# A change to a kernel

A Trainium2 kernel in raw Bass. Each change is traced through the code before it is run; then its result is given, and at the end why.

## The inputs

From the reference program:

~~~python
D_MODEL = 1024
BATCH = 1
SEQ = 256
DEPTH = 2
DEC_BATCH = 8
DEC_SEQ = 8
PAST_LEN = 2048
PAGE_SIZE = 128
N_A_LAYERS = DEPTH // 2
N_B_LAYERS = DEPTH - N_A_LAYERS
SSM_EXPAND = 2
D_INNER = SSM_EXPAND * D_MODEL
SSM_HEAD_DIM = 64
SSM_HEADS = D_INNER // SSM_HEAD_DIM
SSM_GROUPS = 8
SSM_HEADS_PER_GROUP = SSM_HEADS // SSM_GROUPS
D_STATE = 128
CONV_W = 4
CONV_DIM = D_INNER + 2 * SSM_GROUPS * D_STATE
IN_PROJ_DIM = D_INNER + CONV_DIM + SSM_HEADS
SSD_CHUNK = 128
HEAD_DIM = 64
DIL_PATTERNS = ((128, 1), (512, 4), (2048, 16))
N_DIL = len(DIL_PATTERNS)
HEADS_PER_BRANCH = D_MODEL // (2 * HEAD_DIM)
KV_PER_BRANCH = 2
Q_PER_KV = HEADS_PER_BRANCH // KV_PER_BRANCH
N_Q_HEADS = N_DIL * HEADS_PER_BRANCH
N_KV_HEADS = N_DIL * KV_PER_BRANCH
ATTN_OUT_DIM = HEADS_PER_BRANCH * HEAD_DIM
WIN_MAX = max(w for w, _ in DIL_PATTERNS)
WIN_BUF = min(WIN_MAX, PAST_LEN)
ROPE_DIM = HEAD_DIM // 4
ROPE_THETA = 500000.0
Q_BLOCK = 128
PEER_HEADS = 8
PEER_N_KEYS = 128
~~~

The reference program's inputs, by name, type and shape:

~~~text
x_prompt: float32 [1, 256, 1024]
x_sample: float32 [8, 8, 1024]
state_conv: float32 [1, 8, 3, 4096]
state_ssm: float32 [1, 8, 32, 64, 128]
cache_k: float32 [8, 2048, 6, 64]
cache_v: float32 [8, 2048, 6, 64]
p_prompt: float32 [2, 1, 256, 256]
p_sample: float32 [2, 8, 8, 256]
norm_mix: float32 [2, 1024]
norm_ffn: float32 [2, 1024]
norm_ple: float32 [2, 1024]
ssm_w_in: float32 [1, 1024, 6176]
ssm_conv_w: float32 [1, 4, 4096]
ssm_conv_b: float32 [1, 4096]
ssm_dt_bias: float32 [1, 32]
ssm_a_log: float32 [1, 32]
ssm_d: float32 [1, 32]
ssm_norm: float32 [1, 2048]
ssm_w_out: float32 [1, 2048, 1024]
kv_norm: float32 [1024]
w_kv: float32 [1024, 768]
k_norm: float32 [64]
w_q: float32 [1, 1024, 1536]
q_norm: float32 [1, 64]
w_o: float32 [1, 512, 1024]
peer_w_query: float32 [2, 1024, 2048]
peer_sub_keys: float32 [2, 2, 128, 128]
peer_u: float32 [2, 16384, 1024]
peer_v: float32 [2, 16384, 1024]
ple_w_proj: float32 [2, 256, 1024]
ple_w_gate: float32 [2, 1024, 1024]
~~~

## The kernel

This version passes the check below. Parts that the changes do not touch are left out, as marked.

~~~python
import numpy as np
import concourse.bass as bass
import concourse.mybir as mybir
from concourse.alu_op_type import AluOpType as ALU
from contextlib import ExitStack
ACT = mybir.ActivationFunctionType
AX = mybir.AxisListType
F32 = mybir.dt.float32
U32 = mybir.dt.uint32
I32 = mybir.dt.int32
D = 1024
KD = D // 128
NTOK = 320
ROWS = (128, 128, 64)
OFF = (0, 128, 256)
# ... lines 16 to 18 left out
D_INNER, CONV_DIM, HEADS, GROUPS, HG, HP, NS = 2048, 4096, 32, 8, 4, 64, 128
# ... lines 20 to 24 left out
EPS = 1e-6
# ... lines 26 to 29 left out
C_ID, C_TRI, C_STRICT, C_TRIS, C_STRICTS, C_ONES, C_BM, C_ID2, C_IOTA, C_END = 0, 128, 256, 384, 448, 512, 640, 648, 712, 728
# ... lines 31 to 86 left out
    def at(self, key):
        return self.sem, self.counts[key]
# ... lines 89 to 94 left out
def build(nc, I, O, counts):
# ... lines 96 to 98 left out
    with ctx:
        sb = lambda name, shape, dt=F32: ctx.enter_context(nc.sbuf_tensor(name, shape, dt))
# ... lines 101 to 107 left out
        cst = sb("cst", [128, C_END])
        h = sb("h", [128, 3, D])
        u = sb("u", [128, 3, D])
        uT = sb("uT", [128, 16, NTOK])
# ... lines 112 to 131 left out
        def claim(pe, key, hold=False):
            while turn[0] % NB in held:
                turn[0] += 1
            b = turn[0] % NB
            turn[0] += 1
            if hold:
                held.add(b)
            bank_uses[b] += 1
            jobs[key] = b, bank_uses[b]
            if bank_uses[b] > 1:
                pe.wait_ge(bank_free[b].sem, bank_uses[b] - 1)
            return banks[:, b, :]
        def full(key):
            return bank_full[jobs[key][0]].sem, 1
        def full_at(key):
            b, n = jobs.get(key, (0, 1))
            return bank_full[b].sem, n
        def filled(eng, key):
            eng.wait_ge(*full_at(key))
            return banks[:, jobs.get(key, (0, 1))[0], :]
        def free(key):
            return bank_free[jobs.get(key, (0, 1))[0]].sem, 1
        def freed(key):
            b, n = jobs.get(key, (0, 1))
            return bank_free[b].sem, n
        def advance(steps, n=None):
            for _ in steps if n is None else range(n):
                if n is not None:
                    next(steps, None)
        loads = []
        load_index = {}
        def plan_weight(key, matrix, row0, col0, cols, rows=512):
# ... lines 164 to 200 left out
        def load_weights(sp, upto):
            while load_sent[0] < upto:
                i = load_sent[0]
                if i >= NW:
                    sp.wait_ge(*full_at(last_user[i - NW]))
# ... lines 206 to 208 left out
        gvar, grstd, gnwt = (small[:, 32 + 24 * i:56 + 24 * i].rearrange("p (t g) -> p t g", t=3) for i in range(3))
        dt, da, dtmp, dtmp2, dtmp3 = (small[:, 104 + 96 * i:200 + 96 * i].rearrange("p (t g) -> p t g", t=3) for i in range(5))
# ... lines 211 to 214 left out
        ec = small[:, 968:1096].rearrange("p (k b) -> p k b", k=16)
        ngT = small[:, 1096:1112]
        z = area(0, 3, D_INNER)
        bcT = area(6144, 16, NTOK)
# ... lines 219 to 232 left out
        dec = area(T0 + 1024, 2, 512)
        xdt = area(T0 + 2048, 2, 256)
        xdtt = area(T0 + 2560, 2, 256)
        hT = area(T0 + 3072, 8, 256)
        yt = area(T0 + 5120, 2, 256)
        ctm = area(T0 + 5632, 2, 8, 64)
        bm = area(T0 + 6656, 8, 128)
        hfin = area(T0 + 7680, 2, 256)
# ... lines 241 to 244 left out
        h0T = wring[:, 2, :].rearrange("p (s b n) -> p s b n", s=2, b=8)
# ... lines 246 to 316 left out
        hfin_out = [signal(f"final_state_stored{i}") for i in range(2)]
# ... lines 318 to 333 left out
        act_done, dve_done, pool_done = signal("scalar_result"), signal("vector_result"), signal("pool_result")
        def stepper(eng, order):
            def s(ins, sig=None, key=None):
                sig = sig or order
                ins.then_inc(*sig.mark(key))
                eng.wait_ge(sig.sem, sig.n)
            def freeing(ins, key):
                ins.then_inc(*free(key))
                eng.wait_ge(*freed(key))
            return s, freeing
        def step_of(t, g):
            return t * GROUPS + g
# ... lines 346 to 349 left out
        def spread(ap, n):
            return ap.unsqueeze(2).to_broadcast([ap.shape[0], ap.shape[1], n])
# ... lines 352 to 370 left out
        def _(pe):
            def transposes(key, pieces):
                bank = claim(pe, key)
                for col, src in pieces:
                    r, c = src.shape[0], src.shape[-1]
                    mm = pe.transpose(bank[0:c, col:col + r], src, ident[0:r, 0:r])
                mm.then_inc(*full(key))
            def norm_transposes(key, tiles=ALL):
# ... lines 379 to 384 left out
                for t in tiles:
                    for half in range(2):
                        pe.wait_ge(*freed(("uT", key, t, half)))
            def project_block(key, n, kchunks, tiles=ALL):
                acc = {t: claim(pe, (key, n, t)) for t in tiles}
                for half in range(kchunks // 4):
                    w = weight(pe, (key, n, half), (key, n, tiles[-1]))
                    for t in tiles:
                        for k in range(4):
                            kk = half * 4 + k
                            mm = pe.matmul(acc[t][0:ROWS[t], 0:w.shape[2]], uT[:, kk, OFF[t]:OFF[t] + ROWS[t]], w[:, k, :],
                                           start=(kk == 0), stop=(kk == kchunks - 1))
                        if kk == kchunks - 1:
                            mm.then_inc(*full((key, n, t)))
# ... lines 399 to 401 left out
            pe.wait_ge(*cst_in.at("cst"))
# ... lines 403 to 409 left out
            for t in range(3):
                acc = claim(pe, ("dt", t))
                for k in range(KD):
                    mm = pe.matmul(acc[0:ROWS[t], 0:32], uT[:, k, OFF[t]:OFF[t] + ROWS[t]], w_dt[:, k, :],
                                   start=(k == 0), stop=(k == KD - 1))
                mm.then_inc(*full(("dt", t)))
# ... lines 416 to 422 left out
            for n in range(8):
                w = [weight(pe, ("xbc", n, half), ("xbc", 4 * n + 3)) for half in range(2)]
                for j in range(4):
                    acc = claim(pe, ("xbc", 4 * n + j))
                    for k in range(KD):
                        mm = pe.matmul(acc[:, 0:NTOK], w[k // 4][:, k % 4, j * 128:(j + 1) * 128], uT[:, k, :],
                                       start=(k == 0), stop=(k == KD - 1))
                    mm.then_inc(*full(("xbc", 4 * n + j)))
# ... lines 431 to 436 left out
            def sample_states(g):
# ... lines 438 to 444 left out
                for i in range(2):
                    for q in range(2):
                        pe.wait_ge(*freed(("h0T", 2 * g + i, q)))
                bank = claim(pe, ("inter", 2, g))
                for i in range(2):
                    for b in range(8):
                        mm = pe.matmul(bank[0:64, i * 128:(i + 1) * 128], ctm[:, g % 2, b, :], h0T[:, i, b, :],
                                       start=(b == 0), stop=(b == 7))
                mm.then_inc(*full(("inter", 2, g)))
                pe.wait_ge(*dve_done.at(("bm", g)))
                pe.wait_ge(*pool_done.at(("xdt", 2, g)))
                for i in range(2):
                    for q in range(2):
                        bank = claim(pe, ("hupd", 2 * g + i, q))
# ... lines 459 to 465 stand in the diff
                bank = claim(pe, ("seg", t, g))
                for j in range(4):
                    mm = pe.matmul(bank[0:R, j * R:(j + 1) * R], seg_l[0:R, x, j, 0:R], tri_of(t), start=True, stop=True)
                mm.then_inc(*full(("seg", t, g)))
                bank = claim(pe, ("cb", t, g))
                pe.matmul(bank[0:R, 0:R], bcT[:, g, tok], bcT[:, 8 + g, tok], start=True, stop=True)\
                  .then_inc(*full(("cb", t, g)))
                if t == 1:
                    pe.wait_ge(*freed(("state", 0, g)))
# ... lines 475 to 480 stand in the diff
                pe.wait_ge(*pool_done.at(("xdt", t, g)))
                bank = claim(pe, ("y", t, g))
                for j in range(4):
                    mm = pe.matmul(bank[0:R, j * 64:(j + 1) * 64], dec[0:R, x, j * R:(j + 1) * R],
                                   xdt[0:R, x, j * 64:(j + 1) * 64], start=True, stop=True)
                mm.then_inc(*full(("y", t, g)))
                if t < 2:
# ... lines 488 to 496 stand in the diff
            pe.wait_ge(*dve_done.at("da"))
            for b in (16 + 15,):
                pe.wait_ge(*dve_done.at(("silu", b)))
            for t in range(3):
                R = ROWS[t]
                bank = claim(pe, ("cum", t))
                pe.matmul(bank[0:R, 0:32], tri_of(t), da[0:R, t, :], start=True, stop=True)
# ... lines 504 to 521 stand in the diff
            project("out", 2, 16)
            def select(l, t, quads=range(4)):
                for q in quads:
                    bank = claim(pe, ("score", l, t, q))
                    if t < 2:
                        for j in range(4):
                            mm = pe.matmul(bank[:, j * 128:(j + 1) * 128], qT[:, 4 * q + j, OFF[t]:OFF[t] + 128],
                                           skT[:, j % 2, :], start=True, stop=True)
                    elif q < 2:
                        for hf in range(2):
                            for j in range(4):
                                mm = pe.matmul(bank[64 * hf:64 * hf + 64, j * 128:(j + 1) * 128],
                                               qT[:, 8 * hf + 4 * q + j, 256:320], skT[:, j % 2, :], start=True, stop=True)
                    else:
                        mm = pe.matmul(bank[0:64, 0:1], ident[:, 0:64], ident[:, 0:1], start=True, stop=True)
                    mm.then_inc(*full(("score", l, t, q)))
            def combine(l, t, beside=None):
# ... lines 539 to 543 left out
                def rounds(first, last):
                    with pe.Fori(first, last, 1) as i:
                        for d, k in enumerate(VPE):
                            pe.wait_ge(diag_made.sem, i * len(VPE) + (made + d + 1))
                            pe.wait_ge(gathered[k].sem, i * 16 + (base * 16 + 16))
                            for n in range(2):
                                mm = pe.matmul(acc[n][0:R, :], diag[:, d, 0:R], rows_buf[:, k, n * 512:(n + 1) * 512],
                                               start=False, stop=False, skip_group_check=True)
                            mm.then_inc(slot_free[k].sem, 1)
                in_rounds(t, rounds, beside)
                pe.wait_ge(*dve_done.at(("vsum", l, t)))
                for n in range(2):
                    pe.matmul(acc[n][0:R, :], ident if t < 2 else cst[:, C_ID2:C_ID2 + 64], u[:, t, n * 512:(n + 1) * 512],
                              start=False, stop=True).then_inc(*full(("peer", l, t, n)))
                held.clear()
            def ffn(l):
# ... lines 560 to 562 left out
                for n in range(4):
                    w = [weight(pe, (f"query{l}", n, half), ("q", l, 4 * n + 3)) for half in range(2)]
                    for j in range(4):
                        acc = claim(pe, ("q", l, 4 * n + j))
                        for k in range(KD):
                            mm = pe.matmul(acc[:, 0:NTOK], w[k // 4][:, k % 4, j * 128:(j + 1) * 128], uT[:, k, :],
                                           start=(k == 0), stop=(k == KD - 1))
                        mm.then_inc(*full(("q", l, 4 * n + j)))
                    if n == 0:
                        pe.wait_ge(*freed(("sk", l)))
                    else:
                        for b in range(4 * n - 4, 4 * n):
                            pe.wait_ge(*freed(("q", l, b)))
                        select(l, 0, [n - 1])
                for b in range(12, 16):
                    pe.wait_ge(*freed(("q", l, b)))
# ... lines 579 to 593 left out
            def embed(l, group):
# ... lines 595 to 599 left out
                for t in tiles:
                    pe.wait_ge(*freed(("pT", l, t)))
                yield
                for n in range(2):
                    w = weight(pe, (f"pproj{l}{group}", n, 0), (f"pproj{l}", n, tiles[-1]))
                    for t in tiles:
                        acc = claim(pe, (f"pproj{l}", n, t))
                        for k in range(2):
                            mm = pe.matmul(acc[0:ROWS[t], :], pT[:, k, OFF[t]:OFF[t] + ROWS[t]], w[:, k, :],
                                           start=(k == 0), stop=(k == 1))
                        mm.then_inc(*full((f"pproj{l}", n, t)))
                    project_block(f"pgate{l}{group}", n, KD, tiles)
                    yield
            def middle(group):
# ... lines 614 to 627 left out
                for t in tiles:
# ... lines 629 to 633 left out
                    for g in range(4):
                        pe.wait_ge(*freed(("qk", t, g)))
            ffn(0)
            def prompt_scores(t, hd):
                r, j = divmod(hd, 4)
                rows, K = slice(64 * r, 64 * r + 64), 128 * (t + 1)
                per = 3 if t == 0 else 2
                for c in range(t + 1):
                    bank = claim(pe, ("s", t, hd, c))
                    for g in range(c * per, min(3, (c + 1) * per)):
                        mm = pe.matmul(bank[:, (g - c * per) * K:(g - c * per + 1) * K], qkT[rows, 4 * g + j, OFF[t]:OFF[t] + 128],
                                       qkT[rows, 12 + g, 0:K], start=True, stop=True)
                    mm.then_inc(*full(("s", t, hd, c)))
            def prompt_values(t, hd):
                r, x, n = hd // 4, hd % 2, 3 * (t + 1)
                pe.wait_ge(*act_done.at(("p", t, hd)))
# ... lines 650 to 652 left out
                for c in range(t + 1):
                    pe.wait_ge(*freed(("pt", t, hd, c)))
                bank = claim(pe, ("o", t, hd))
                for b in range(n):
                    g, kb = divmod(b, t + 1)
                    mm = pe.matmul(bank[:, 0:64], pt[:, x, b, :], kvs[:, kb, 384 + (2 * g + r) * 64:448 + (2 * g + r) * 64],
                                   start=(b == 0), stop=(b == n - 1))
                mm.then_inc(*full(("o", t, hd)))
# ... lines 661 to 675 left out
            def sample_scores(p):
                for c in range(7):
                    pe.wait_ge(*freed(("kc", p, c)))
                for c in range(4):
                    bank = claim(pe, ("ss", p, c))
                    for b2 in range(2):
                        rows, q = slice(64 * b2, 64 * b2 + 64), qst[:, :, 2 * p + b2, :]
                        keys = kcT[:, 13 * b2 + 4 * c:13 * b2 + 4 * c + (4 if c < 3 else 1), :]
                        g = (1, 2, 2, 0)[c]
                        mm = pe.matmul(bank[rows, 0:128 * keys.shape[1]], q[:, g, :], keys, start=True, stop=True)
                        if c == 3:
                            for g in range(3):
                                mm = pe.matmul(bank[rows, 128 + 16 * g:144 + 16 * g], q[:, g, :],
                                               qkT[:, 12 + g, 256 + 16 * p:272 + 16 * p], start=True, stop=True)
                    mm.then_inc(*full(("ss", p, c)))
            def sample_values(p):
                pe.wait_ge(*act_done.at(("sp", p)))
# ... lines 693 to 697 left out
                for c in range(4):
                    pe.wait_ge(*freed(("spt", p, c)))
# ... lines 700 to 702 left out
                for b2 in range(2):
                    rows = slice(64 * b2, 64 * b2 + 64)
                    for b in range(13):
                        pe.matmul(bank[rows, 0:128], pts[:, b, rows], cache[:, p % 2, 1, 13 * b2 + b, :], start=(b == 0), stop=False)
                    for g in range(3):
                        mm = pe.matmul(bank[rows, 0:128], pts[0:16, 13 + g, rows], vnew[0:16, p, 128 * g:128 * g + 128],
                                       start=False, stop=(g == 2))
                mm.then_inc(*full(("so", p)))
# ... lines 711 to 722 left out
            for t in range(2):
                pe.wait_ge(*freed(("oT", t)))
# ... lines 725 to 728 left out
        def _(sp):
            def load_gain(i, name, row, last=None):
                if last is not None:
                    sp.wait_ge(*u_ready.at(last))
                sp.dma_start(gain[:, i, :], row.to_broadcast([128, D])).then_inc(*gain_in[i].mark(name, 16))
            sp.dma_start(cst[:, :], I["constants"]).then_inc(*cst_in.mark("cst", 16))
# ... lines 735 to 745 left out
            sp.dma_start(a_bc, I["ssm_a_log"].to_broadcast([128, 32])).then_inc(vec_in.sem, 16)
            sp.dma_start(dtb_bc, I["ssm_dt_bias"].to_broadcast([128, 32])).then_inc(vec_in.sem, 16)
            sp.dma_start(d_bc, I["ssm_d"].to_broadcast([128, 32])).then_inc(vec_in.sem, 16)
            load_weights(sp, load_index[("out", 0, 0)])
            for q in range(8):
                sp.wait_ge(*freed(("newst", q)))
# ... lines 752 to 760 left out
            for t in range(3):
                for half in range(2):
                    sp.wait_ge(*full_at(("uT", "mix0", t, half)))
            for blk in range(16):
# ... lines 765 to 769 left out
                if blk == 2:
                    for g in range(8):
                        sp.wait_ge(*freed(("hfin", g)))
                        sp.dma_start(O["prompt_ssm"][0, 0, 4 * g:4 * g + 4, :, :].rearrange("(i h) p n -> (h p) i n", i=2),
                                     hfin[:, g % 2, :].rearrange("p (i n) -> p i n", i=2)).then_inc(*hfin_out[g % 2].mark(g, 16))
# ... lines 775 to 795 left out
            def load_cache(p):
                for w, name in enumerate(("cache_k", "cache_v")):
                    for b2 in range(2):
                        rows, dst = I[name][2 * p + b2], cache[:, p % 2, w, 13 * b2:13 * b2 + 13, :]
# ... lines 800 to 806 left out
            sp.wait_ge(*freed(("yT", 2, 3)))
# ... lines 808 to 811 left out
            sp.dma_start(gq, I["q_norm"].to_broadcast([128, 64])).then_inc(qk_gain_in.sem, 16)
            sp.dma_start(gk, I["k_norm"].rearrange("(a d) -> a d", a=1).to_broadcast([128, 64])).then_inc(qk_gain_in.sem, 16)
# ... lines 814 to 819 left out
            for t in range(2):
                for half in range(2):
                    sp.wait_ge(*full_at(("uT", "mix1P", t, half)))
# ... lines 823 to 832 left out
            sp.wait_ge(*full_at(("uT", "mix1S", 2, 1)))
            sp.wait_ge(*dve_done.at(("osb", 1)))
            sp.wait_ge(*full_at(("oT", 1)))
# ... lines 836 to 838 left out
            for g in range(4):
                sp.wait_ge(*full_at(("qk", 2, g)))
            sp.wait_ge(stored.sem, 96)
            load_cache(1)
            for p in (2, 3):
                sp.wait_ge(*full_at(("so", p - 2)))
                load_cache(p)
            load_weights(sp, load_index[("query1", 0, 0)])
            sp.wait_ge(*full_at(("wo", 0, 0)))
# ... lines 848 to 854 left out
            for g in (6, 7):
                sp.wait_ge(*hfin_out[g % 2].at(g))
                sp.wait_ge(*newst_out[g % 2].at(g))
        @block.scalar
        def _(act):
            s, freeing = stepper(act, act_order)
            def norm(key, ready, tiles=ALL):
                act.wait_ge(*dve_done.at("small"))
                for t in tiles:
                    act.wait_ge(*ready(t))
                    s(act.activation(u[0:ROWS[t], t, :], h[0:ROWS[t], t, :], ACT.Square,
                                     accum_out=ssq[0:ROWS[t], t:t + 1]), squares, (key, t))
# ... lines 867 to 898 left out
            for b in range(CONV_BLKS):
                bank = filled(act, ("xbc", b))
                act.wait_ge(*pool_done.at(("rawstate", b)))
                s(act.activation(raw[:, b % 4, 3:259], bank[:, 0:256], ACT.Copy))
                freeing(act.activation(raw[:, b % 4, 259:347].rearrange("p (b w) -> p b w", b=8)[:, :, 3:11],
                                       bank[:, 256:320].rearrange("p (b w) -> p b w", b=8), ACT.Copy), ("xbc", b))
                if b >= 1:
                    conv_tanh(b - 1)
                if 7 <= b <= 27 and b % 4 == 3:
                    take_tokens(b // 4 - 1)
            conv_tanh(CONV_BLKS - 1)
            for q in range(8):
                bank = filled(act, ("newst", q))
                if q >= 2:
                    act.wait_ge(*newst_out[q % 2].at(q - 2))
                freeing(act.activation(newst[0:27, q % 2, :], bank[0:27, :], ACT.Copy), ("newst", q))
            for t in range(3):
# ... lines 916 to 947 stand in the diff
                    if t == 2 and q == 0:
                        act.wait_ge(*dve_done.at(("gate_in", l, 0, 3)))
                    if t < 2 or q < 2:
                        freeing(act.activation(sc[:, t % 2, 4 * q:4 * q + 4, :], bank.rearrange("p (j r) -> p j r", j=4), ACT.Copy),
                                ("score", l, t, q))
                    else:
                        freeing(act.activation(small[0:64, 1201:1202], bank[0:64, 0:1], ACT.Copy), ("score", l, t, q))
            def gate_exp(l, t):
                x, n = t % 2, HPT[t] * TOPK
                act.wait_ge(*dve_done.at(("gate_in", l, t, HPT[t] // 2 - 1)))
                s(act.activation(pgate[:, x, 0:n], pgate[:, x, 0:n], ACT.Exp), act_done, ("gate_exp", l, t))
            def coefficients(l, t, beside=None):
                x, n = t % 2, HPT[t] * TOPK
                act.wait_ge(*dve_done.at(("gelu_in", l, t)))
                s(act.activation(ptmp[:, 0:n], ptmp[:, 0:n], ACT.Tanh, scale=0.7978845608028654), act_done, ("gelu_tanh", l, t))
# ... lines 963 to 1012 left out
            def middle(group):
# ... lines 1014 to 1039 left out
                for t in tiles:
                    for g in range(4):
# ... lines 1042 to 1046 left out
                        else:
                            act.wait_ge(*dve_done.at("qst_zero"))
                            for r in range(2):
                                rows = slice(64 * r, 64 * r + 64)
# ... lines 1051 to 1082 left out
            def sample_keys(p):
                for c in range(7):
                    bank = filled(act, ("kc", p, c))
                    n = min(26, 4 * c + 4) - 4 * c
                    if p >= 1:
                        act.wait_ge(*full_at(("ss", p - 1, 3)))
# ... lines 1089 to 1093 left out
            def sample_turn(p):
                for c in range(4):
                    bank = filled(act, ("spt", p, c)).rearrange("p (b r) -> p b r", b=4)
                    if p >= 1:
                        act.wait_ge(*full_at(("so", p - 1)))
# ... lines 1099 to 1111 left out
        def _(dve):
            s, freeing = stepper(dve, dve_order)
            def rsqrt(r, v, tmp):
                s(dve.tensor_scalar(tmp.bitcast(U32), v.bitcast(U32), 1, None, ALU.logical_shift_right))
                s(dve.tensor_scalar(r.bitcast(I32), tmp.bitcast(I32), -1.0, float(0x5F3759DF), ALU.mult, ALU.add))
                for _ in range(4):
                    s(dve.tensor_tensor(tmp, r, r, ALU.mult))
                    s(dve.tensor_tensor(tmp, tmp, v, ALU.mult))
                    s(dve.tensor_scalar(tmp, tmp, -0.5, 1.5, ALU.mult, ALU.add))
                    s(dve.tensor_tensor(r, r, tmp, ALU.mult))
# ... lines 1122 to 1138 left out
            dve.wait_ge(*act_done.at("dt_ln"))
# ... lines 1140 to 1147 left out
            s(dve.scalar_tensor_tensor(da, dt, -1.0, repeat(a_bc, 3), ALU.mult, ALU.mult), dve_done, "da")
            for n in range(4):
                for t in range(3):
                    zz = z[0:ROWS[t], t, n * 512:(n + 1) * 512]
                    dve.wait_ge(*act_done.at(("ztanh", n, t)))
# ... lines 1153 to 1155 left out
            def conv(b):
                dve.wait_ge(*freed(("xbc", b)))
                if b >= 3:
                    dve.wait_ge(*act_done.at(("ctanh", b - 3)))
# ... lines 1160 to 1169 left out
            def silu(b):
                dve.wait_ge(*act_done.at(("ctanh", b)))
                e = sg[:, b % 3, :]
                s(dve.tensor_scalar(e, e, 0.5, 0.5, ALU.mult, ALU.add))
                if 8 <= b < 16:
                    for t in range(3):
                        dve.wait_ge(*full_at(("tok", b // 4 - 2, t)))
# ... lines 1177 to 1179 left out
                conv(b)
                if b >= 1:
                    silu(b - 1)
            silu(CONV_BLKS - 1)
            def decays(n):
                t, g = divmod(n, GROUPS)
                R, x = ROWS[t], n % 2
                if n >= 2:
                    dve.wait_ge(*full_at(("seg", (n - 2) // 8, (n - 2) % 8)))
                s(dve.tensor_tensor(seg_l[0:R, x, :, 0:R], repeat(strict_of(t), 4), spread(da[0:R, t, 4 * g:4 * g + 4], R),
                                    ALU.mult), dve_done, ("seg", t, g))
            for q in range(8):
                dve.wait_ge(*full_at(("newst", q)))
# ... lines 1193 to 1209 stand in the diff
                    s(dve.tensor_tensor(bm[0:64, :, :], repeat(btok[0:64, 2, g * 128:(g + 1) * 128], 8),
                                        spread(cst[0:64, C_BM:C_BM + 8], 128), ALU.mult), dve_done, ("bm", g))
                    for i in range(2):
                        blk = 2 * g + i
                        dve.wait_ge(*pool_done.at(("h0s", blk)))
                        if blk >= 2:
                            dve.wait_ge(*hnew_out[blk % 2].at(blk - 2))
                        for q in range(2):
                            bank = filled(dve, ("hupd", blk, q))
                            freeing(dve.tensor_tensor(hnew[:, i, 4 * q:4 * q + 4, :], h0[:, blk % 3, 4 * q:4 * q + 4, :],
                                                      bank.rearrange("p (b n) -> p b n", b=4), ALU.add), ("hupd", blk, q))
                        s(dve.tensor_copy(small[:, 1200:1201], cst[:, 0:1]), dve_done, ("hnew", blk))
                y = yt[0:R, x, :]
                if n >= 2:
                    dve.wait_ge(*act_done.at(("gsq", (n - 2) // 8, (n - 2) % 8)))
                dve.wait_ge(*pool_done.at(("dxs", t, g)))
                if t == 0:
                    bank = filled(dve, ("y", t, g))
                    freeing(dve.tensor_tensor(y, bank[0:R, 0:256], dxs[0:R, x, :], ALU.add), ("y", t, g))
                else:
                    bank = filled(dve, ("inter", t, g))
                    freeing(dve.tensor_tensor(heads(y), heads(bank[0:R, 0:256]), spread(ex[0:R, t, 4 * g:4 * g + 4], 64),
                                              ALU.mult), ("inter", t, g))
                    s(dve.tensor_tensor(y, y, dxs[0:R, x, :], ALU.add))
                    bank = filled(dve, ("y", t, g))
                    freeing(dve.tensor_tensor(y, y, bank[0:R, 0:256], ALU.add), ("y", t, g))
                zz = z[0:R, t, g * 256:(g + 1) * 256]
                s(dve.tensor_tensor(zz, zz, y, ALU.mult), dve_done, ("gated", t, g))
                if t == 0:
                    bank = filled(dve, ("state", t, g))
                    freeing(dve.tensor_copy(hT[:, g, :], bank[:, 0:256]), ("state", t, g))
                if t == 1:
                    s(dve.tensor_tensor(heads(hT[:, g, :]), heads(hT[:, g, :]), spread(ex[:, t, 64 + 4 * g:68 + 4 * g], 64), ALU.mult))
# ... lines 1243 to 1258 stand in the diff
                        hh = h[0:ROWS[t], t, n * 512:(n + 1) * 512]
                        bank = filled(dve, (key, n, t))
                        freeing(dve.tensor_tensor(hh, hh, bank[0:ROWS[t], :], ALU.add), (key, n, t))
                        if n == 1:
                            dve_done.counts[("h", "mix", l, t)] = dve_done.n + 1
                            s(dve.tensor_copy(small[:, 1200:1201], cst[:, 0:1]), dve_done, ("h", "mix", l, t))
            def top16(values, out_v, out_i):
                for half in range(2):
                    o = slice(8 * half, 8 * half + 8)
                    s(dve.max(out_v[:, o], values))
                    s(dve.max_index(out_i[:, o], out_v[:, o], values))
                    if half == 0:
                        s(dve.match_replace(values, out_v[:, o], values, -3.0e38))
            def pick_quad(l, t, q):
                x, hs, hcs, n = t % 2, slice(2 * q, 2 * q + 2), slice(4 * q, 4 * q + 4), 2 * TOPK
                ks = slice(n * q, n * q + n)
                dve.wait_ge(*freed(("score", l, t, q)))
                for hc in range(4 * q, 4 * q + 4):
                    top16(sc[:, x, hc, :], top_v[:, hc, :], top_i[:, hc, :])
                    yield
                pair = top_v[:, hcs, :].rearrange("p (h c) k -> p h c k", c=2)
                grid = cand[:, hs, :].rearrange("p h (a b) -> p h a b", a=TOPK)
                s(dve.tensor_tensor(grid, pair[:, :, 0, :].unsqueeze(3).to_broadcast([128, 2, TOPK, TOPK]),
                                    pair[:, :, 1, :].unsqueeze(2).to_broadcast([128, 2, TOPK, TOPK]), ALU.add))
                for hd in (2 * q, 2 * q + 1):
                    top16(cand[:, hd, :], best_v[:, hd, :], best_j[:, hd, :])
                    yield
                s(dve.tensor_copy(top_f[:, hcs, :], top_i[:, hcs, :]))
                for shift, dst in ((True, best_a), (False, best_b)):
                    j32 = ptmp.bitcast(U32)[:, 0:n].rearrange("p (h k) -> p h k", h=2)
                    s(dve.tensor_scalar(j32, best_j[:, hs, :], 4 if shift else 15, None,
                                        ALU.logical_shift_right if shift else ALU.bitwise_and))
                    s(dve.tensor_copy(dst[:, hs, :], j32))
                yield
                keys = top_f[:, hcs, :].rearrange("p (h c) k -> p h c k", c=2)
                for c, (pos, dst) in enumerate(((best_a, pick1), (best_b, pick2))):
                    hot = onehot[:, ks, :]
                    s(dve.tensor_tensor(hot, pos[:, hs, :].rearrange("p h k -> p (h k)").unsqueeze(2).to_broadcast([128, n, 16]),
                                        cst[:, C_IOTA:C_IOTA + 16].unsqueeze(1).to_broadcast([128, n, 16]), ALU.is_equal))
                    hot4 = hot.rearrange("p (h k) a -> p h k a", h=2)
                    s(dve.tensor_tensor(hot4, hot4, keys[:, :, c, :].unsqueeze(2).to_broadcast([128, 2, TOPK, 16]), ALU.mult))
                    s(dve.tensor_reduce(dst[:, ks], hot, AX.X, ALU.add))
                    yield
                s(dve.scalar_tensor_tensor(pick1[:, ks], pick1[:, ks], float(PK), pick2[:, ks], ALU.mult, ALU.add))
                s(dve.tensor_scalar(expert[:, x, ks], pick1[:, ks], float(l * EXPERTS), None, ALU.add), dve_done, ("expert", l, t, q))
                g = pgate[:, x, ks].rearrange("p (h k) -> p h k", h=2)
                s(dve.tensor_tensor(g, best_v[:, hs, :], best_v[:, hs, 0:1].to_broadcast([128, 2, TOPK]), ALU.subtract),
                  dve_done, ("gate_in", l, t, q))
# ... lines 1307 to 1309 left out
            def normalise_gates(l, t):
                H, x = HPT[t], t % 2
                g = pgate[:, x, 0:H * TOPK].rearrange("p (h k) -> p h k", h=H)
                dve.wait_ge(*act_done.at(("gate_exp", l, t)))
# ... lines 1314 to 1316 left out
            def dots(l, t, first, last):
                cols, base = pact[:, t % 2, :].rearrange("p (n k) -> p n k", k=PSLOTS), u_base(l, t)
                with dve.Fori(first, last, 1) as i:
                    for k in range(PSLOTS):
                        dve.wait_ge(gathered[k].sem, i * 16 + (base * 16 + 16))
                        dve.scalar_tensor_tensor(rows_buf[:, k, :], rows_buf[:, k, :], 1.0, u[:, t, :], ALU.mult, ALU.mult,
                                                 accum_out=cols[:, bass.ds(i, 1), k]).then_inc(slot_free[k].sem, 1)
            def gelu(l, t):
# ... lines 1325 to 1333 left out
                dve.wait_ge(*act_done.at(("gelu_tanh", l, t)))
                s(dve.scalar_tensor_tensor(coef[:, x, 0:n], q, 1.0, ptmp2[:, 0:n], ALU.add, ALU.mult), dve_done, ("coef", l, t))
            def sum_rows(l, t, beside=None, pace=1):
# ... lines 1337 to 1339 left out
                def slots(first, last):
                    with dve.Fori(first, last, 1) as i:
                        for k, before, ahead in ((VDVE[0], VDVE[1], 1), (VDVE[1], VDVE[0], 2)):
                            dve.wait_ge(slot_free[before].sem, i + (base + ahead))
                            dve.wait_ge(gathered[k].sem, i * 16 + (base * 16 + 16))
                            dve.scalar_tensor_tensor(u[:, t, :], rows_buf[:, k, :], cols[:, bass.ds(i, 1), k], u[:, t, :],
                                                     ALU.mult, ALU.add).then_inc(slot_free[k].sem, 1)
                in_rounds(t, slots, beside, pace)
                dve.wait_ge(slot_free[VDVE[1]].sem, base + rounds + 1)
                s(dve.tensor_copy(small[:, 1200:1201], cst[:, 0:1]), dve_done, ("vsum", l, t))
            def take_peer(l, t):
                for n in range(2):
                    bank = filled(dve, ("peer", l, t, n))
                    freeing(dve.tensor_copy(h[0:ROWS[t], t, n * 512:(n + 1) * 512], bank[0:ROWS[t], :]), ("peer", l, t, n))
                s(dve.tensor_copy(small[:, 1200:1201], cst[:, 0:1]), dve_done, ("h", "peer", l, t))
            def ffn(l):
                norm(f"ffn{l}", FFN_GAIN)
# ... lines 1357 to 1367 stand in the diff
                    sum_rows(l, t, following, 3)
                    advance(following)
                    normalise_gates(l, t + 1)
                    take_peer(l, t)
                    if t == 0:
                        dots(l, 1, 0, peer_rounds(1))
                        gelu(l, 1)
                prompt = middle("P") if l == 0 else embed(1, "P")
                in_rounds(2, lambda first, last: dots(l, 2, first, last), prompt)
                gelu(l, 2)
                sum_rows(l, 2, prompt)
                advance(prompt)
# ... lines 1380 to 1382 left out
            def embed(l, group):
# ... lines 1384 to 1386 left out
                for n in range(2):
                    for t in tiles:
                        R = ROWS[t]
                        gt = sgate[0:R, t, :]
                        dve.wait_ge(*freed((f"pgate{l}{group}", n, t)))
# ... lines 1392 to 1397 left out
            def middle(group):
# ... lines 1399 to 1412 left out
                for t in tiles:
                    dve.wait_ge(*act_done.at(("qsq", t)))
# ... lines 1415 to 1451 left out
            def prompt_max(t, hd):
                x, n = hd % 2, 384 * (t + 1)
                dve.wait_ge(*masks_in.at("P"))
                if hd >= 2:
                    dve.wait_ge(*full_at(("o", t, hd - 2)))
# ... lines 1457 to 1463 left out
            def prompt_out(t, hd):
                x = hd % 2
                dve.wait_ge(*act_done.at(("p", t, hd)))
# ... lines 1467 to 1470 left out
            for t in range(2):
                if t == 1:
                    dve.wait_ge(*full_at(("oT", 0)))
# ... lines 1474 to 1481 left out
            def sample_max(p):
                dve.wait_ge(*masks_in.at("S"))
                if p >= 1:
                    for c in range(4):
                        dve.wait_ge(*full_at(("spt", p - 1, c)))
# ... lines 1487 to 1491 left out
            def sample_out(p):
                dve.wait_ge(*act_done.at(("sp", p)))
                s(dve.reciprocal(rz[:, 0:1], zsum[:, 0:1]))
                bank = filled(dve, ("so", p))
                if p >= 1:
                    dve.wait_ge(*full_at(("soT", p - 1)))
# ... lines 1498 to 1519 left out
        def _(pool):
# ... lines 1521 to 1523 left out
            for half in range(2):
                pool.wait_ge(*freed(("rows", half)))
            for b in range(CONV_BLKS):
# ... lines 1527 to 1530 left out
                pool.wait_ge(*freed(("xbc", b)))
# ... lines 1532 to 1535 left out
            for n in range(3 * GROUPS):
                t, g = divmod(n, GROUPS)
                R, x = ROWS[t], n % 2
                pool.wait_ge(*freed(("cum", t)))
                pool.wait_ge(*freed(("tok", g // 2, t)))
                if n >= 2:
                    tp, gp = divmod(n - 2, GROUPS)
                    pool.wait_ge(*full_at(("y", tp, gp)))
                    pool.wait_ge(*full_at(("state", tp, gp) if tp < 2 else ("hupd", 2 * gp + 1, 1)))
                    pool.wait_ge(*dve_done.at(("gated", tp, gp)))
# ... lines 1546 to 1551 left out
                if t == 2:
                    if g >= 2:
                        pool.wait_ge(*full_at(("inter", 2, g - 2)))
# ... lines 1555 to 1557 left out
                    pool.wait_ge(*freed("ec"))
                    for i in range(2):
                        blk = 2 * g + i
                        for q in range(2):
                            pool.wait_ge(*full_at(("h0T", blk, q)))
# ... lines 1563 to 1599 left out
def kernel(**inputs):
# ... lines 1601 to 1606 left out
    def program(counts):
        nc = bacc.Bacc("TRN2", target_bir_lowering=False, num_devices=1)
        I = {n: nc.dram_tensor(n, a.shape, F32, kind="ExternalInput").ap() for n, a in arrays.items()}
# ... lines 1610 to 1616 left out
~~~

## The check

Each version is built for the chip and then run in the instruction-level simulator with its race detector on. The run must end, and the outputs must be finite and agree with the reference within bounds. A version can fail by a data race, a semaphore race, a deadlock, NaN or inf, wrong values, a read of memory that it has not written, or a refusal by the build. The simulator fills memory that was never written with NaN and refuses most reads of bytes that still belong to an earlier tile. The race detector takes semaphore waits and drains, with what follows from them, as order. Queue order serves between TensorE's matmuls and transposes, except in the row-tile case below; on another engine it does not order a compute instruction's write after an earlier compute instruction's read, whatever the distance. It also counts as data races, when nothing orders them, two engines on one PSUM bank and 32-partition quadrant, reads included; two matmuls from different row tiles of one tiling mode into one bank and quadrant; and two Pool instructions in which different Q7 cores both read or both write the same 16 partitions, the cores being counted from each operand's start partition. A wait on an engine's compute instruction covers its earlier compute instructions. Most reads of SBUF or PSUM bytes last written under another tensor's name are refused, padding included.

## Change 1, to the kernel above

~~~diff
--- before.py
+++ after.py
@@ -459,7 +459,7 @@
                         mm = pe.matmul(bank[:, :], xdtt[0:64, x, i * 128:(i + 1) * 128],
                                        bm[0:64, 4 * q:4 * q + 4, :], start=True, stop=True)
                         mm.then_inc(*full(("hupd", 2 * g + i, q)))
-            def scan_group(t, g):
+            def scan_front(t, g):
                 R, x = ROWS[t], step_of(t, g) % 2
                 tok = slice(OFF[t], OFF[t] + R)
                 pe.wait_ge(*dve_done.at(("seg", t, g)))
@@ -475,6 +475,11 @@
                     bank = claim(pe, ("inter", t, g))
                     pe.matmul(bank[:, 0:256], bcT[:, 8 + g, tok], hT[:, g, :], start=True, stop=True)\
                       .then_inc(*full(("inter", t, g)))
+            def final_state(g):
+                pe.wait_ge(*freed(("state", 1, g)))
+                transposes(("hfin", g), [(i * 128, hT[:, g, i * 128:(i + 1) * 128]) for i in range(2)])
+            def scan_back(t, g):
+                R, x = ROWS[t], step_of(t, g) % 2
                 if t == 2:
                     sample_states(g)
                 pe.wait_ge(*dve_done.at(("m", t, g)))
@@ -488,9 +493,13 @@
                     bank = claim(pe, ("state", t, g))
                     pe.matmul(bank[:, 0:256], btok[:, t, g * 128:(g + 1) * 128], xdtt[:, x, :], start=True, stop=True)\
                       .then_inc(*full(("state", t, g)))
-                if t == 1:
-                    pe.wait_ge(*freed(("state", 1, g)))
-                    transposes(("hfin", g), [(i * 128, hT[:, g, i * 128:(i + 1) * 128]) for i in range(2)])
+                if GROUPS < step_of(t, g) <= 2 * GROUPS:
+                    final_state(step_of(t, g) - 1 - GROUPS)
+            def turn_rows(t):
+                pe.wait_ge(*dve_done.at(("ynorm", t)))
+                for q in range(4):
+                    transposes(("yT", t, q), [(j * 128, z[0:ROWS[t], t, (4 * q + j) * 128:(4 * q + j + 1) * 128])
+                                              for j in range(4)])
             for q in range(6):
                 for t in range(3):
                     pe.wait_ge(*freed(("tok", q, t)))
@@ -504,18 +513,20 @@
                 pe.matmul(bank[0:R, 32:64], strict_of(t), da[0:R, t, :], start=True, stop=True)
                 pe.matmul(bank[0:R, 64:96], ones[0:R, 0:R], da[0:R, t, :], start=True, stop=True)\
                   .then_inc(*full(("cum", t)))
-                if t == 2:
-                    bank = claim(pe, "ec")
-                    for hd in range(HEADS):
-                        rows, k = slice(64 * (hd % 2), 64 * (hd % 2) + 64), hd // 2
-                        mm = pe.matmul(bank[rows, k * 8:(k + 1) * 8], da[0:64, 2, hd:hd + 1].to_broadcast([64, 64]),
-                                       cst[0:64, C_BM:C_BM + 8], start=True, stop=True)
-                    mm.then_inc(*full("ec"))
-                for g in range(GROUPS):
-                    scan_group(t, g)
-                pe.wait_ge(*dve_done.at(("ynorm", t)))
-                for q in range(4):
-                    transposes(("yT", t, q), [(j * 128, z[0:R, t, (4 * q + j) * 128:(4 * q + j + 1) * 128]) for j in range(4)])
+            bank = claim(pe, "ec")
+            for hd in range(HEADS):
+                rows, k = slice(64 * (hd % 2), 64 * (hd % 2) + 64), hd // 2
+                mm = pe.matmul(bank[rows, k * 8:(k + 1) * 8], da[0:64, 2, hd:hd + 1].to_broadcast([64, 64]),
+                               cst[0:64, C_BM:C_BM + 8], start=True, stop=True)
+            mm.then_inc(*full("ec"))
+            scan_front(0, 0)
+            for n in range(3 * GROUPS):
+                if n + 1 < 3 * GROUPS:
+                    scan_front(*divmod(n + 1, GROUPS))
+                scan_back(*divmod(n, GROUPS))
+                if n % GROUPS == 0 and n > 0:
+                    turn_rows(n // GROUPS - 1)
+            turn_rows(2)
             for t in range(3):
                 for q in range(4):
                     pe.wait_ge(*freed(("yT", t, q)))
@@ -916,32 +927,39 @@
                 R = ROWS[t]
                 bank = filled(act, ("cum", t))
                 freeing(act.activation(ex[0:R, t, :], bank[0:R, 0:96], ACT.Exp), ("cum", t))
+            bank = filled(act, "ec")
+            freeing(act.activation(ec, bank[:, 0:128].rearrange("p (k b) -> p k b", k=16), ACT.Exp), "ec")
+            def decay_exp(n):
+                (t, g), x = divmod(n, GROUPS), n % 2
+                R = ROWS[t]
+                if n >= 2:
+                    act.wait_ge(*full_at(("y", (n - 2) // 8, (n - 2) % 8)))
+                bank = filled(act, ("seg", t, g))
+                freeing(act.activation(dec[0:R, x, 0:4 * R], bank[0:R, 0:4 * R], ACT.Exp), ("seg", t, g))
+            decay_exp(0)
+            for n in range(3 * GROUPS):
+                (t, g), x = divmod(n, GROUPS), n % 2
+                R = ROWS[t]
+                if n + 1 < 3 * GROUPS:
+                    decay_exp(n + 1)
                 if t == 2:
-                    bank = filled(act, "ec")
-                    freeing(act.activation(ec, bank[:, 0:128].rearrange("p (k b) -> p k b", k=16), ACT.Exp), "ec")
-                for g in range(GROUPS):
-                    x, n = step_of(t, g) % 2, step_of(t, g)
-                    if n >= 2:
-                        act.wait_ge(*full_at(("y", (n - 2) // 8, (n - 2) % 8)))
-                    bank = filled(act, ("seg", t, g))
-                    freeing(act.activation(dec[0:R, x, 0:4 * R], bank[0:R, 0:4 * R], ACT.Exp), ("seg", t, g))
-                    if t == 2:
-                        for i in range(2):
-                            for q in range(2):
-                                bank = filled(act, ("h0T", 2 * g + i, q))
-                                if g >= 1:
-                                    act.wait_ge(*full_at(("inter", 2, g - 1)))
-                                freeing(act.activation(h0T[:, i, 4 * q:4 * q + 4, :],
-                                                       bank.rearrange("p (b n) -> p b n", b=4), ACT.Copy),
-                                        ("h0T", 2 * g + i, q))
-                    if t == 1:
-                        bank = filled(act, ("hfin", g))
-                        if g >= 2:
-                            act.wait_ge(*hfin_out[g % 2].at(g - 2))
-                        freeing(act.activation(hfin[:, g % 2, :], bank[:, 0:256], ACT.Copy), ("hfin", g))
-                    act.wait_ge(*dve_done.at(("gated", t, g)))
-                    s(act.activation(yt[0:R, x, :], z[0:R, t, g * 256:(g + 1) * 256], ACT.Square,
-                                     accum_out=gvar[0:R, t, g:g + 1]), act_done, ("gsq", t, g))
+                    for i in range(2):
+                        for q in range(2):
+                            bank = filled(act, ("h0T", 2 * g + i, q))
+                            if g >= 1:
+                                act.wait_ge(*full_at(("inter", 2, g - 1)))
+                            freeing(act.activation(h0T[:, i, 4 * q:4 * q + 4, :],
+                                                   bank.rearrange("p (b n) -> p b n", b=4), ACT.Copy),
+                                    ("h0T", 2 * g + i, q))
+                if GROUPS < n <= 2 * GROUPS:
+                    gf = n - 1 - GROUPS
+                    bank = filled(act, ("hfin", gf))
+                    if gf >= 2:
+                        act.wait_ge(*hfin_out[gf % 2].at(gf - 2))
+                    freeing(act.activation(hfin[:, gf % 2, :], bank[:, 0:256], ACT.Copy), ("hfin", gf))
+                act.wait_ge(*dve_done.at(("gated", t, g)))
+                s(act.activation(yt[0:R, x, :], z[0:R, t, g * 256:(g + 1) * 256], ACT.Square,
+                                 accum_out=gvar[0:R, t, g:g + 1]), act_done, ("gsq", t, g))
             def take_scores(l, t, quads=range(4)):
                 for q in quads:
                     bank = filled(act, ("score", l, t, q))
@@ -1193,17 +1211,38 @@
             for q in (6, 7):
                 dve.wait_ge(*newst_out[q % 2].at(q))
             s(dve.memset(ctm[:, :, :, :], 0.0), dve_done, "scan_area")
-            decays(0)
-            for n in range(3 * GROUPS):
-                t, g = divmod(n, GROUPS)
-                R, x = ROWS[t], n % 2
-                if n + 1 < 3 * GROUPS:
-                    decays(n + 1)
+            def mix(n):
+                (t, g), x = divmod(n, GROUPS), n % 2
+                R = ROWS[t]
                 bank = filled(dve, ("cb", t, g))
                 freeing(dve.tensor_tensor(cbm[0:R, x, 0:R], bank[0:R, 0:R], tri_of(t), ALU.mult), ("cb", t, g))
                 dve.wait_ge(*freed(("seg", t, g)))
                 d = dec[0:R, x, 0:4 * R].rearrange("p (j r) -> p j r", j=4)
                 s(dve.tensor_tensor(d, d, repeat(cbm[0:R, x, 0:R], 4), ALU.mult), dve_done, ("m", t, g))
+            def scale_rows(t):
+                R = ROWS[t]
+                dve.wait_ge(*act_done.at(("gsq", t, GROUPS - 1)))
+                s(dve.tensor_scalar(gvar[0:R, t, :], gvar[0:R, t, :], 1.0 / 256, EPS, ALU.mult, ALU.add))
+                rsqrt(grstd[0:R, t, :], gvar[0:R, t, :], gnwt[0:R, t, :])
+                zg = z[0:R, t, :].rearrange("p (g d) -> p g d", g=GROUPS)
+                s(dve.tensor_tensor(zg, zg, spread(grstd[0:R, t, :], 256), ALU.mult), dve_done, ("ynorm", t))
+            def turn_rows(t):
+                R = ROWS[t]
+                for q in range(4):
+                    bank = filled(dve, ("yT", t, q))
+                    freeing(dve.tensor_tensor(uT[:, 4 * q:4 * q + 4, OFF[t]:OFF[t] + R],
+                                              bank.rearrange("p (j r) -> p j r", j=4)[:, :, 0:R],
+                                              spread(ngT[:, 4 * q:4 * q + 4], R), ALU.mult), ("yT", t, q))
+            decays(0)
+            decays(1)
+            mix(0)
+            for n in range(3 * GROUPS):
+                t, g = divmod(n, GROUPS)
+                R, x = ROWS[t], n % 2
+                if n + 2 < 3 * GROUPS:
+                    decays(n + 2)
+                if n + 1 < 3 * GROUPS:
+                    mix(n + 1)
                 if t == 2:
                     if g >= 1:
                         dve.wait_ge(*full_at(("hupd", 2 * g - 1, 1)))
@@ -1243,16 +1282,10 @@
                     bank = filled(dve, ("state", t, g))
                     freeing(dve.tensor_tensor(hT[:, g, :], hT[:, g, :], bank[:, 0:256], ALU.add), ("state", t, g))
                 if g == GROUPS - 1:
-                    dve.wait_ge(*act_done.at(("gsq", t, g)))
-                    s(dve.tensor_scalar(gvar[0:R, t, :], gvar[0:R, t, :], 1.0 / 256, EPS, ALU.mult, ALU.add))
-                    rsqrt(grstd[0:R, t, :], gvar[0:R, t, :], gnwt[0:R, t, :])
-                    zg = z[0:R, t, :].rearrange("p (g d) -> p g d", g=GROUPS)
-                    s(dve.tensor_tensor(zg, zg, spread(grstd[0:R, t, :], 256), ALU.mult), dve_done, ("ynorm", t))
-                    for q in range(4):
-                        bank = filled(dve, ("yT", t, q))
-                        freeing(dve.tensor_tensor(uT[:, 4 * q:4 * q + 4, OFF[t]:OFF[t] + R],
-                                                  bank.rearrange("p (j r) -> p j r", j=4)[:, :, 0:R],
-                                                  spread(ngT[:, 4 * q:4 * q + 4], R), ALU.mult), ("yT", t, q))
+                    scale_rows(t)
+                if g == 0 and t > 0:
+                    turn_rows(t - 1)
+            turn_rows(2)
             def add_to_h(key, l):
                 for n in range(2):
                     for t in range(3):
@@ -1357,11 +1390,14 @@
                 s(dve.tensor_copy(u[64:128, 2, :], u[0:64, 2, :]))
                 per_quad = peer_rounds(0) // 4
                 advance(pick_quad(l, 0, 0))
-                for q in range(1, 4):
-                    advance(pick_quad(l, 0, q))
-                    dots(l, 0, (q - 1) * per_quad, q * per_quad)
+                advance(pick_quad(l, 0, 1))
+                for q in range(4):
+                    following = pick_quad(l, 0, q + 2) if q < 2 else iter(())
+                    for r in range(q * per_quad, (q + 1) * per_quad):
+                        dots(l, 0, r, r + 1)
+                        advance(following, 3)
+                    advance(following)
                 normalise_gates(l, 0)
-                dots(l, 0, 3 * per_quad, 4 * per_quad)
                 gelu(l, 0)
                 for t in range(2):
                     following = pick(l, t + 1)
~~~

### Trace

1. Hunks in the diff's order.
 - PE: `scan_group` is split into `scan_front` (seg, cb, and for t == 1 inter) and `scan_back` (sample states, y, state). `final_state(g)` (hfin) moves one step later. `turn_rows` claims four yT banks.
 - PE main loop: all `cum` banks, then `ec`, come before the scan. Then front(n+1) precedes back(n), with `turn_rows(t-1)` after back(8) and back(16).
 - ACT: `ec` is read early, `decay_exp(n+1)` precedes the rest of step n, and hfin is read one step later.
 - DVE: `mix` (cb bank, `cbm`, `dec`) runs one step ahead and `decays` (`seg_l`) two ahead. `scale_rows` stays at g == 7, and `turn_rows(t-1)` goes to the end of steps 8 and 16.
 - DVE ffn: two quads are picked first, then `dots` goes one round at a time with `pick_quad` pieces between.

2. `seg_l` has two slots. `decays(n+2)` waits on `full_at(("seg", n))`. PE raises this in front(n), issued before back(n-1), so for n = 0 the wait for decays(2) is met by front(0). The slot is read and finished before it is rewritten. Closed by the line `dve.wait_ge(*full_at(("seg", (n - 2) // 8, (n - 2) % 8)))`.

3. `dec` and `cbm` have two slots. `decay_exp(n+1)` waits for y(n-1), the last reader of slot (n+1)%2, and y(n-1) itself waits for `("m", n-1)`. `mix(n+1)` waits `freed(("seg", n+1))`. `cbm` is written and read only by DVE, with a `freeing` or `s` wait after each instruction. Closed.

4. `hT`: inter(1,g) reads it after `freed(("state", 0, g))`. DVE rescales hT[:, g] only after `filled(dve, ("inter", t, g))`. `final_state(g)` waits `freed(("state", 1, g))`. Steps 9 to 16 give g = 0 to 7 on both PE and ACT, so the hfin counts agree. For g = 7 the read falls in step 16, which needs only state blocks 0 and 1. SP issues the hfin stores at `blk == 2`, after those blocks' turn in the loop. The load lines are left out, but nothing printed closes a cycle there.

5. The bank ring. Does the new claim order still let every claim find its bank freed? `claim` hands out `turn[0] % NB` in order and waits for the previous user of that bank to be freed. `banks[:, b, :]` takes 512 fp32 columns in the hupd matmul, a full 2 KiB bank. The Trainium skill's PSUM page gives 8 banks per partition, so NB is at most 8. Take NB = 8 with nothing held.
 First trips: cum ×3, ec, seg0, cb0, seg1, cb1 make 8 claims. y0, state0, seg2 and cb2 then reuse the cum and ec banks, freed by ACT before `decay_exp(0)` and its loop. Closed.
 Steps n = 0 to 6: four claims per trip (seg n+1, cb n+1, y n, state n). Each waits for a user two trips back. Closed.

6. Steady t = 1: six claims per trip, in the order seg(n+1), cb(n+1), inter(n+1), y(n), state(n), hfin(n-1).
 - inter(n+1) waits for seg(n), freed by ACT in `decay_exp(n)`.
 - y(n) waits for cb(n), freed by `mix(n)` in DVE's step n-1.
 - state(n) waits for inter(n), freed in DVE's step n after `mix(n+1)`. That needs cb(n+1), already issued.
 - hfin waits for y(n-1).
 No cycle here.

7. The trip where `turn_rows(0)` enters, n = 8. Number the claims:
 - From n = 7: seg8 0, cb8 1, inter8 2, y7 3, state7 4.
 - From n = 8: seg9 5, cb9 6, inter9 7, y8 8, state8 9. No hfin, since `GROUPS < step_of(t, g)` is false at 8. Then yT(0,0..3) 10 to 13.
 - From n = 9: seg10 14, cb10 15, inter10 16.
 Waits: yT 10 to 13 need claims 2 to 5 freed: inter8, y7, state7, seg9. inter8 is freed in DVE's step 8 before its `turn_rows(0)`, and seg9 by ACT's `decay_exp(9)`. seg10 needs cb9, freed by `mix(9)` in DVE's step 8. All of these are met.
 cb10 (15) needs claim 7, inter9.

8. Who frees inter9? Only DVE, in step n = 9: `bank = filled(dve, ("inter", t, g))` followed by `freeing(...)`. Before that line, step 9 runs `decays(11)` (needs seg9 full, met) and then `mix(10)`. Its first line is `bank = filled(dve, ("cb", t, g))` with (1,2), that is cb10 full. PE cannot issue the cb10 matmul, because `claim(pe, ("cb", t, g))` in scan_front(10) waits at `pe.wait_ge(bank_free[b].sem, bank_uses[b] - 1)` for inter9's release. DVE's stream is in order, so it cannot reach inter9's drain. PE waits for DVE and DVE for PE: a cycle.

9. Could something break the cycle?
 - A smaller NB: the claim NB places after inter9 would be cb10 or an earlier one, since exactly eight claims separate them. It would wait for the same release and sit ahead of cb10, so the cycle remains.
 - Held banks only shrink the ring.
 - The inter claim really sits in scan_front under t == 1: the diff's context shows `bank = claim(pe, ("inter", t, g))` there, and step 9 is (1,1).
 - Another engine freeing it: ACT and Pool free no inter bank in any printed line, and a release under that key belongs to DVE.
 The old order drained inter(t,g) before any later cb was asked for, so it had no such dependence. The cycle does not depend on timing.

10. The second crossing, n = 16. front(17) has seg and cb only. yT(1,q) follows hfin(7) and waits for h0T, inter(2,0), hupd0 and hupd1, all drained in ACT's and DVE's step 16 before DVE's `turn_rows(1)`. seg18 and cb18 wait for hupd2 and hupd3, also drained in step 16. In steady t = 2 (12 claims) hupd waits for y(n-1), seg(n+1), cb(n+1) and h0T, each obtainable. No second cycle.

11. ffn: `pick_quad` pieces touch `sc`, `cand`, `ptmp` and `onehot`, while `dots` touches `rows_buf` and `pact`. Picking quad q+2 is finished by `advance(following)` before the rounds of quad q+1. `gelu` comes after everything. Nothing printed objects, and this code lies beyond the stall.

12. Weighing: the buffer slots and the hT, hfin and dec orders close by printed waits. The one fault is the PSUM ring at n = 9, where cb10 takes inter9's bank while DVE wants cb10 before draining inter9. It is certain on every schedule and comes before any output of the scan is complete. The forecast is a deadlock between PE and DVE.

Verdict before the run: it deadlocks (chance of passing: 3 in 100).

### Result

The version deadlocked.

~~~text
DeadlockException: Deadlock detected!
simulate(): machine quiescent with 11 timeline(s) still parked — deadlock:
  Core 0: PE waits for ACT, ACT waits for PE.
  The program has branches, so an instruction said to be still to come may never run.
  Core 0: PE is stuck at I-1015 (Matmult, kernel.py:471): bank_free3 (Sem111) is 15 and must be >= 16. ACT I-5354 (Activation, kernel.py:959) would add 1, but comes 12 instructions after I-5333, where ACT is stuck; 56 more instructions would add to it.
  Core 0: ACT is stuck at I-5333 (Activation, kernel.py:959): bank_full7 (Sem107) is 16 and must be >= 17. PE I-1031 (Matmult, kernel.py:376) would add 1, but comes 11 instructions after I-1015, where PE is stuck; 56 more instructions would add to it.
  Core 0: PL is stuck at I-14776 (EventSemaphore, just before kernel.py:1583): bank_full5 (Sem105) is 16 and must be >= 17. PE I-1025 (Matmult, kernel.py:489) would add 1, but comes 7 instructions after I-1015, where PE is stuck; 56 more instructions would add to it.
  Core 0: DVE is stuck at I-8189 (TensorTensor, kernel.py:1218): bank_full3 (Sem103) is 16 and must be >= 17. PE I-1015 (Matmult, kernel.py:471) would add 1, but PE is stuck at it; 55 more instructions would add to it.
  Core 0: SP is stuck at I-4469 (DMACopy, kernel.py:784): bank_free7 (Sem115) is 16 and must be >= 17. ACT I-5333
~~~

## Trying a fix

Step 8 already found this cycle. With eight banks, cb10 (claim 15) lands on bank 3, where PE wants inter9's release: `bank_free3` 15 against 16. DVE waits in `mix(10)` for `bank_full3` 17. ACT's hfin(0) and Pool's y9 lie behind the stuck PE.

~~~diff
--- before.py
+++ after.py
@@ -1242,5 +1242,5 @@
                 if n + 2 < 3 * GROUPS:
                     decays(n + 2)
-                if n + 1 < 3 * GROUPS:
+                if t != 1 and n + 1 < 3 * GROUPS:
                     mix(n + 1)
                 if t == 2:
@@ -1270,4 +1270,6 @@
                     freeing(dve.tensor_tensor(heads(y), heads(bank[0:R, 0:256]), spread(ex[0:R, t, 4 * g:4 * g + 4], 64),
                                               ALU.mult), ("inter", t, g))
+                    if t == 1:
+                        mix(n + 1)
                     s(dve.tensor_tensor(y, y, dxs[0:R, x, :], ALU.add))
                     bank = filled(dve, ("y", t, g))
~~~

In t = 1 DVE now drains inter(n) before it asks for cb(n+1). Inter9 needs only front(9), dxs of step 9 and gsq of step 7, none of which needs cb10. `mix` still precedes the y drain, and t = 2 keeps its order, where hupd needs cb(n+1) freed first. Recounting both crossings over eight banks leaves no cycle. What remains is the scan's left-out lines and the finer interleaving of `dots`, which the stall hid. Chance of passing: 85 in 100.

The patched version passed the check.

The run confirms that no stall or race is left in this order; it was not run on a chip. The patch cures the cycle, since inter9's release no longer depends on cb10. It orders more than the cycle needs in t = 1: `mix(n + 1)` now also waits for dxs(n), gsq(n-2) and the inter drain, in all eight steps, though the count shows the cycle at step 9. The ffn hunk passed with the rest, not alone.

## Why change 1 failed

The rule comes from the code: `claim` waits until the bank's previous user is freed, and each engine meets its waits in program order, so a drain must not stand behind a fill that needs its bank. Before the change, `scan_group` claimed cb for step n+1 only after step n's claims, and DVE drained inter(n) before asking for it. The same semaphore waits would hang a chip on every schedule.

The trace in hindsight. Step 8 decided it, on the count in step 7: claims 7 and 15 share a bank, and DVE asks for cb10 before draining inter9. Both hold.

The result settles step 5's assumption "Take NB = 8". `bank_full3` is Sem103, `bank_full7` Sem107, `bank_free3` Sem111 and `bank_free7` Sem115, which fits eight banks in consecutive numbering. It also agrees with step 9 that the inter claim sits in the front: between cb10 at line 471 on bank 3 and y9 at line 489 on bank 5 stands one claim, inter10. Step 12's pair, PE and DVE, is the real cycle although the headline names ACT.

Step 10 rested on left-out lines for the h0T claims. The patched version, which keeps the order of t = 2, bears out its finding of no second cycle. Step 11 rested partly on left-out lines too, and that code has now run as well.

To carry over. When a software-pipelining change moves claims or drains in a shared PSUM bank ring, number the claims across each trip, including trips with extra claims, and check that the drain of each bank's previous user does not depend, directly or through other engines, on the new fill of that bank.
